# A change to a kernel

A Trainium2 kernel in raw Bass. Each change is traced through the code before it is run; then its result is given, and at the end why.

## The inputs

From the reference program:

~~~python
D_MODEL = 1024
BATCH = 1
SEQ = 512
DEPTH = 1
DEC_BATCH = 8
DEC_SEQ = 1
PAST_LEN = 4096
PAGE_SIZE = 128
D_CONV = D_MODEL
CONV_K = 31
GLA_HEADS = 4
GLA_DK = D_MODEL // 2
GLA_DV = D_MODEL
GLA_HK = GLA_DK // GLA_HEADS
GLA_HV = GLA_DV // GLA_HEADS
GLA_RANK = 16
GLA_TAU = 16.0
GLA_CHUNK = 64
D_FF = ((8 * D_MODEL // 3 + 255) // 256) * 256
N_ADA = 9
EPS = 1e-6
IN_SPLITS = (D_CONV, D_CONV, GLA_DK, GLA_DK, GLA_DV, GLA_DV, GLA_RANK, D_MODEL, D_MODEL)
N_IN = sum(IN_SPLITS)
kernel_name = 'hybrid_conformer_gla_decoder_step'
_drawn_inputs = setup_inputs
def setup_inputs(seed: int = 0) -> dict:
    key = jax.random.key(seed)
    ks = jax.random.split(key, 40)
    def nrm(k, shape, scale):
        return jax.random.normal(k, shape, dtype=jnp.float32) * scale
    def gain(k, shape):
        return 1.0 + nrm(k, shape, 0.02)
    L = DEPTH
    return {
        'x_prompt': nrm(ks[0], (BATCH, SEQ, D_MODEL), 1.0),
        'x_sample': nrm(ks[1], (DEC_BATCH, DEC_SEQ, D_MODEL), 1.0),
        'c_prompt': nrm(ks[2], (BATCH, D_MODEL), 1.0),
        'c_sample': nrm(ks[3], (DEC_BATCH, D_MODEL), 1.0),
        'state_conv': nrm(ks[4], (L, DEC_BATCH, CONV_K - 1, D_CONV), 0.5),
        'state_gla': nrm(ks[5], (L, DEC_BATCH, GLA_HEADS, GLA_HK, GLA_HV), 0.5),
        'w_ada': nrm(ks[6], (L, D_MODEL, N_ADA * D_MODEL), 0.5 * D_MODEL ** -0.5),
        'b_ada': nrm(ks[7], (L, N_ADA * D_MODEL), 0.01),
        'norm_ffn1': gain(ks[8], (L, D_MODEL)),
        'ffn1_gate': nrm(ks[9], (L, D_MODEL, D_FF), D_MODEL ** -0.5),
        'ffn1_up': nrm(ks[10], (L, D_MODEL, D_FF), D_MODEL ** -0.5),
        'ffn1_down': nrm(ks[11], (L, D_FF, D_MODEL), D_FF ** -0.5),
        'norm_mix': gain(ks[12], (L, D_MODEL)),
        'w_in': nrm(ks[13], (L, D_MODEL, N_IN), D_MODEL ** -0.5),
        'conv_w': nrm(ks[14], (L, CONV_K, D_CONV), CONV_K ** -0.5),
        'conv_b': nrm(ks[15], (L, D_CONV), 0.02),
        'conv_ln_g': gain(ks[16], (L, D_CONV)),
        'conv_ln_b': nrm(ks[17], (L, D_CONV), 0.02),
        'w_conv_out': nrm(ks[18], (L, D_CONV, D_MODEL), D_CONV ** -0.5),
        'w_alpha': nrm(ks[19], (L, GLA_RANK, GLA_DK), GLA_RANK ** -0.5),
        'b_alpha': nrm(ks[20], (L, GLA_DK), 0.1),
        'gla_norm': gain(ks[21], (L, GLA_DV)),
        'w_gla_out': nrm(ks[22], (L, GLA_DV, D_MODEL), GLA_DV ** -0.5),
        'w_out': nrm(ks[23], (L, D_MODEL, D_MODEL), D_MODEL ** -0.5),
        'norm_ffn2': gain(ks[24], (L, D_MODEL)),
        'ffn2_gate': nrm(ks[25], (L, D_MODEL, D_FF), D_MODEL ** -0.5),
        'ffn2_up': nrm(ks[26], (L, D_MODEL, D_FF), D_MODEL ** -0.5),
        'ffn2_down': nrm(ks[27], (L, D_FF, D_MODEL), D_FF ** -0.5),
        'norm_final': gain(ks[28], (D_MODEL,)),
        'w_ada_final': nrm(ks[29], (D_MODEL, 2 * D_MODEL), 0.5 * D_MODEL ** -0.5),
        'b_ada_final': nrm(ks[30], (2 * D_MODEL,), 0.01),
    }
def setup_inputs(seed=0):
    import zlib
    import numpy as np
    out = dict(_drawn_inputs(seed))
    spreads = {}
    factors = {'norm_ffn1': 8.0,
     'conv_b': 8.0,
     'conv_ln_g': 64.0,
     'conv_ln_b': 64.0,
     'gla_norm': 64.0,
     'norm_ffn2': 22.698,
     'norm_final': 7.582,
     'b_ada_final': 4.214}
    for name, (base, spread) in spreads.items():
        noise = np.random.default_rng([zlib.crc32(name.encode()), seed]).standard_normal(out[name].shape)
        drawn = base * np.exp(spread * noise) if base else spread * noise
        out[name] = __import__('jax').numpy.asarray(drawn.astype(out[name].dtype))
    for name, factor in factors.items():
        out[name] = (out[name] * factor).astype(out[name].dtype)
    return out
~~~

## The kernel

This version passes the check below. Parts that the changes do not touch are left out, as marked.

~~~python
from contextlib import ExitStack
import numpy as np
import concourse.bass as bass
from concourse import mybir
F32 = mybir.dt.float32
F32R = mybir.dt.float32r
BF16 = mybir.dt.bfloat16
U16 = mybir.dt.uint16
ALU = mybir.AluOpType
ACT = mybir.ActivationFunctionType
AX_X = mybir.AxisListType.X
P = 128
D = 1024
KT = D // P
NP = 512
NS = 8
N = NP + NS
HALF = N // 2
FF = 2816
TAPS = 31
HEADS = 4
DK = 128
DV = 256
RANK = 16
# ... lines 25 to 29 left out
GROUPS = [8, 8, 6]
W_IN = {"ca": 0, "cb": 1024, "q": 2048, "k": 2560, "v": 3072, "r": 4096, "a": 5120,
        "gc": 5136, "gg": 6160}
VECS = ["norm_ffn1", "norm_mix", "norm_ffn2", "norm_final", "conv_b", "conv_ln_g", "conv_ln_b",
        "gla_norm", "b_alpha"]
VROW = {name: 8 * j for j, name in enumerate(VECS)}
NVEC = 8 * 8 + 4
TAPS_AT = [1, 2, 1, 1, 2, 0, 1, 2, 1, 2, 2, 0]
# ... lines 38 to 44 left out
CG = 32
(SH1, SC1, GT1, SH2, SC2, GT2, SH3, SC3, GT3, SHF, SCF) = range(11)
class Lin:
    def __init__(self, base, per=0, i=None):
        self.base, self.per, self.i = base, per, i
    def __add__(self, k):
        return Lin(self.base + k, self.per, self.i)
    def half(self):
        return Lin(self.base // 2, self.per // 2, self.i)
    def value(self, mul=1, add=0):
        v = self.base * mul + add
        return v if self.i is None else self.i * (self.per * mul) + v
class Chain:
    def __init__(self, eng, sem):
        self.eng, self.sem, self.n = eng, sem, Lin(0)
# ... lines 60 to 69 left out
        self.eng.wait_ge(self.sem, self.n.value(add=-back))
# ... lines 71 to 73 left out
def bodies(eng, count, peel):
    if peel:
        yield None, 0
    with eng.Fori(0, count - peel) as i:
# ... lines 78 to 90 stand in the diff
        n += units
    return at, n
def decoder_step(nc, a, o):
    at, UNITS = plan()
    A = {k: v for k, v in a.items()}
    with ExitStack() as ctx:
        def sb(name, shape, dt=F32):
            return ctx.enter_context(nc.sbuf_tensor(name, shape, dt))
        def overlay(*views):
            out = []
            for name, shape, dt in views[:-1]:
                with nc.sbuf_tensor(name, shape, dt) as t:
                    out.append(t)
            name, shape, dt = views[-1]
            out.append(sb(name, shape, dt))
            return out
        def sem(name):
            return ctx.enter_context(nc.semaphore(name))
        raw = sb("raw", [P, 2, KT, 256])
# ... lines 110 to 116 stand in the diff
        off = 0
        for name, cols in (("E", 2 * NP), ("M", 2 * N), ("EB", N), ("QS", NP), ("SC", NP), ("KTK", NP),
# ... lines 119 to 127 left out
        work = sb("work", [P, BF])
# ... lines 129 to 137 left out
        SB = wk("SB").rearrange("p (c n) -> p c n", c=NC)
        ST = wk("ST").rearrange("p (b n) -> p b n", b=NS)
# ... lines 140 to 154 stand in the diff
        cw = sb("cw", [P, TAPS * KT])
        masks = sb("masks", [P, len(LEVELS) + 1, P], BF16)
        ident = sb("ident", [P, P])
        ones = sb("ones", [P, P])
        sel = sb("sel", [P, 10])
# ... lines 160 to 162 left out
        c_f = sb("c_f", [P, KT, CG])
        t8 = sb("t8", [P, 2, NS])
# ... lines 165 to 171 stand in the diff
        ysrow = d[0:NS, 0:2, :].rearrange("p a n -> p (a n)")[:, 0:D]
        crow = rows[0:9, 0:D]
# ... lines 174 to 180 left out
        sT = convs[:, 2 * D:].rearrange("p (t b j) -> p t b j", t=KT, b=NS)
        def ada_slot(m):
# ... lines 183 to 188 stand in the diff
        pu = [ctx.enter_context(nc.psum_tensor(f"pu{p}", [P, 2, 512], F32)) for p in range(2)]
        pg = ctx.enter_context(nc.psum_tensor("pg", [P, 4, 512], F32))
# ... lines 191 to 193 left out
        s_w0, s_raw = sem("first_raw_loaded"), [sem("raw0_loaded"), sem("raw1_loaded")]
        s_free = sem("raw_slabs_found_free")
        s_hi, s_lo, s_done = sem("w_hi_ready"), sem("w_lo_ready"), sem("unit_done")
        s_evac = [sem("even_unit_out_of_psum"), sem("odd_unit_out_of_psum")]
        s_const = sem("consts_ready")
        s_ld = {k: sem("loaded_" + k) for k in ("c", "xs", "vec", "b", "cw", "st", "wa")}
        s_x0 = [sem(f"x_chunk{c}_loaded") for c in range(4)]
        s_ts, s_tsd, s_dg, s_rb = sem("token_sums_by_act"), sem("token_sums_by_dve"), sem("rstd_diagonals_ready"), sem("rstd_spread")
# ... lines 202 to 207 stand in the diff
        s_sq, s_sqf, s_ss = sem("square_ready"), sem("square_added"), sem("sums_in_psum")
        s_root, s_rstd, s_xn = sem("root_ready"), sem("rstd_ready"), sem("x_times_rstd")
        s_hf, s_hh, s_h = sem("h_full"), sem("h_hi_ready"), sem("h_split")
        s_ln = sem("conv_tiles_added")
        s_cen = sem("conv_tile_centered")
        s_ahi, s_a, s_x = sem("hidden_hi_ready"), sem("hidden_split"), sem("x_updated")
        s_ct, s_cts, s_cst = sem("u_tails_transposed"), sem("u_tails_staged"), sem("u_tails_stored")
        s_cvt, s_cve, s_cvs = sem("state_conv_transposed"), sem("state_conv_read"), sem("sample_conv_done")
# ... lines 216 to 221 stand in the diff
        s_gt = sem("r_tanh_ready")
        s_gsp = [sem(f"gate_spilled{j}") for j in range(4)]
        s_gr = {k: sem("gate_reloaded_" + k) for k in ("r", "gc", "gg")}
        s_gd, s_ge, s_gk = sem("gla_diff_ready"), sem("gla_exp_ready"), sem("gla_v_head_ready")
# ... lines 226 to 230 left out
        s_o, s_oe = sem("gla_o_ready"), sem("gla_o_read")
# ... lines 232 to 234 left out
        s_om, s_or = sem("o_root_ready"), sem("o_rstd_ready")
# ... lines 236 to 241 left out
        w_ada, w_in = A["w_ada"][0], A["w_in"][0]
# ... lines 243 to 247 left out
        def halves(v):
            return v.rearrange("p (e n) -> p e n", e=2)
        @block.sync
        def _(sp):
# ... lines 252 to 266 left out
            def pair(n, w, c, c2=None, k=KT, r0=0):
                load(n, 0, cols(w, c, k, r0), k)
                w2, c2 = c2 if c2 is not None else (w, c + 256)
                load(n + 2, 1, cols(w2, c2, k, r0), k)
# ... lines 271 to 280 left out
            sp.dma_start(xsrow, A["x_sample"].rearrange("b t d -> (b t) d")).then_inc(s_ld["xs"], 16)
            for name in VECS:
                v = A[name] if name == "norm_final" else A[name][0]
                r = v.shape[0] // P
                sp.dma_start(vrow[VROW[name]:VROW[name] + r, :], v.rearrange("(r n) -> r n", n=P)
                             ).then_inc(s_ld["vec"], 16)
# ... lines 287 to 295 stand in the diff
            with sp.Fori(0, 2) as i:
                for j, g in enumerate(("r", "gc", "gg")):
# ... lines 298 to 310 left out
        def _(pool):
            def ada_load(m, w, c):
                pool.wait_ge(s_ad, m.value(add=-1))
                dst, s_loaded, _ = ada_slot(m)
                v = w.rearrange("(k p) n -> p k n", p=P)
                pool.dma_start(dst, v[:, :, bass.ds(c, 256)]).then_inc(s_loaded, 16)
# ... lines 317 to 361 left out
            for r in range(2):
# ... lines 363 to 374 stand in the diff
            pool.wait_ge(s_tsd, 2)
            pool.wait_ge(s_tp, 3 + KT)
            rows_st = A["state_conv"][0].rearrange("(g b) j f -> g (b j) f", g=2)
            for g in range(2):
                pool.dma_start(convs[0:120, g * D:(g + 1) * D], rows_st[g]).then_inc(s_ld["st"], 16)
# ... lines 380 to 386 stand in the diff
            pool.wait_ge(s_cts, 1)
            pool.dma_start(o["conv_p"][0, 0], flat(sg[:])[0:TAPS - 1, 0:D]).then_inc(s_cst, 16)
            pool.dma_start(o["conv_s"][0, :, TAPS - 2, :], flat(sg[:])[TAPS - 1:TAPS - 1 + NS, 0:D]
                           ).then_inc(s_cst, 16)
# ... lines 391 to 398 stand in the diff
                    pool.dma_start(ST, st_in[h + 1]).then_inc(s_st, 16)
            pool.wait_ge(s_oe, 2 * HEADS)
# ... lines 401 to 406 left out
            pool.wait_ge(s_h, 3 * KT)
# ... lines 408 to 413 stand in the diff
        def _(pe):
            mm = nc.tensor.matmul
            def weights_and_psum(n, p):
                pe.wait_ge(s_lo, n.value(add=1))
                if n.i is not None or n.base >= 2:
                    pe.wait_ge(s_evac[p], n.half().value())
            def unit(n, p, hi, lo, k_tiles=KT, ready=None, done=1):
                weights_and_psum(n, p)
                for k in range(k_tiles):
                    if ready is not None:
                        s, v, first = ready
                        if k == 0 and first > 1:
                            pe.wait_ge(s, v + first)
                        elif k >= first or k == 0:
                            pe.wait_ge(s, v + k + 1)
                    for j, (w, m) in enumerate(((w_hi, hi), (w_hi, lo), (w_lo, hi))):
                        for e in range(2):
                            last = mm(pu[p][:, e, 0:HALF], w[p][:, k, :], m[:, k, e * HALF:(e + 1) * HALF],
                                      start=(k == 0 and j == 0), stop=(k == k_tiles - 1 and j == 2))
                last.then_inc(s_done, done)
            def unit_pair(n, hi, lo, s, v, between=None):
                for p in range(2):
                    weights_and_psum(n + p, p)
                for k in range(KT):
# ... lines 438 to 440 left out
                    for p in range(2):
# ... lines 442 to 445 left out
                        if k == KT - 1:
                            last.then_inc(s_done, 1)
            def ada(m):
                slot = m.base % 2
                src, s_loaded, v = ada_slot(m)
                pe.wait_ge(s_ar, m.value(add=-1))
# ... lines 452 to 462 stand in the diff
                    pe.wait_ge(s_mod, m.value(add=-1))
                pe.wait_ge(s_ar, m.value(1, 1))
                for e in range(2):
                    last = mm(pg[:, slot, 10 * e:10 * e + 10], rows_a[:, slot, e * P:(e + 1) * P], sel[:],
                              start=True, stop=True)
                last.then_inc(s_at, 1)
            def sums(src, ps=pg, start=True, stop=True):
                for e in range(2):
                    last = mm(ps[:, e, 0:HALF], ones[:], src[:, e * HALF:(e + 1) * HALF],
                              start=start, stop=stop)
                return last
# ... lines 474 to 478 left out
            def first_ada(i):
                if i >= 2:
                    pe.wait_ge(s_ar, i - 1)
                src, s_loaded, v = first_slot(i)
# ... lines 483 to 532 left out
            def rest(k):
                if k in (2, 4):
                    two_slabs(k + 2)
                if k == 6:
                    pe.wait_ge(s_const, CONSTS)
                    pe.wait_ge(s_ld["cw"], 32)
                    pe.wait_ge(s_mod, ADA0)
                    for g in range(2):
                        last = nc.tensor.transpose(pg[:, 1, 160 + g * 124:160 + g * 124 + 124], cwrow[:, g, :],
                                                   ident[0:124, 0:124])
# ... lines 543 to 549 stand in the diff
                            ada(Lin(m + c // 2, 2, i))
                            ada(Lin(m + c // 2 + 1, 2, i))
# ... lines 552 to 554 left out
                for g in range(3):
                    n0 = at[f"up{which}_{g}"]
# ... lines 557 to 562 stand in the diff
                            ada_part(c, ADA_UP[g] + 2 * k, i)
                    a0 = HIDDEN0 + (which - 1) * (FF // P) + sum(GROUPS[:g])
                    with pe.Fori(0, 2) as i:
                        for c in range(4):
                            unit(Lin(at[f"down{which}_{g}"] + c, 4, i), c % 2, f_hi, f_lo, GROUPS[g],
# ... lines 568 to 577 stand in the diff
                for t in range(t0, t0 + 4):
                    if t >= 4:
                        pe.wait_ge(s_cve, t - 3)
                    transpose_state(t)
            def transpose_state(t):
                for g in range(2):
                    last = nc.tensor.transpose(pg[:, t % 4, g * 120:(g + 1) * 120],
                                               convs[0:120, g * D + t * P:g * D + (t + 1) * P], ident[0:120, 0:120])
                last.then_inc(s_cvt, 1)
# ... lines 587 to 607 stand in the diff
                last.then_inc(s_ct, 1)
# ... lines 609 to 616 stand in the diff
                for e in range(2):
                    last = mm(pg[:, b + e, 0:HALF], walpha[:, h * DK:(h + 1) * DK],
# ... lines 619 to 703 left out
            with pe.Fori(0, 2) as i:
                for hh in range(2):
                    h = Lin(hh, 2, i)
                    for s in range(6):
# ... lines 708 to 724 left out
                        if s == 5:
                            sample_o_rows(h)
                            gram(h, 6)
                            gram(h, 7, tile(qk, h.value(2)))
                            sample_o(h)
# ... lines 730 to 738 stand in the diff
                if h == 1:
                    pe.wait_ge(s_rstd, 3)
                if h >= 2:
                    pe.wait_ge(s_or, h - 1)
                for e in range(2):
                    for t in range(2):
# ... lines 745 to 752 stand in the diff
                o_sums(c)
            with pe.Fori(0, 1) as i:
                for c in range(4):
                    unit(Lin(at["yconv"] + 4 + c, 4, i), c % 2, h_hi, h_lo)
            for name, hi, lo, s, v in (("ygla", o_hi, o_lo, s_osp, 0),
                                       ("out", h_hi, h_lo, s_mp, 0)):
                with pe.Fori(0, 2) as i:
# ... lines 760 to 765 stand in the diff
            for t in range(KT):
                last = nc.tensor.transpose(pu[0][0:NS, t // 4, (t % 4) * P:(t % 4 + 1) * P], x[:, t, NP:N], ident[:])
# ... lines 768 to 776 left out
        def _(act):
            af = nc.scalar.activation
# ... lines 779 to 785 left out
            def step(n, more=True):
                act.wait_ge(s_done, n.value(1, 1))
                if more:
                    c = n.base % 4
                    split_hi(n + 2, c % 2, ((c + 2) // 2) % 2)
            def first_rows(i):
                slot = i % 2
                if i >= 2:
                    act.wait_ge(s_at, i - 1)
                act.wait_ge(s_ad, i + 1)
                nc.scalar.copy(rows_a[:, slot], pg[:, 2 + slot, 0:256]).then_inc(s_ar, 1)
            def ada_rows(m):
                slot = m.base % 2
                if m.i is not None or m.base >= 2:
# ... lines 800 to 805 stand in the diff
                if t.i is not None or t.base >= 2:
                    act.wait_ge(s_sqf, t.value(add=KT * (q - 1) - 1))
                if s is not None:
                    act.wait_ge(s, t.value(add=v + 1))
                af(sg[:, t.base % 2, :], tile(src, t.value()), ACT.Square).then_inc(s_sq, 1)
# ... lines 811 to 855 left out
            for t in range(0, KT, 2):
# ... lines 857 to 867 left out
                for k in (t, t + 1):
                    act.wait_ge(s_hf, k + 1)
# ... lines 870 to 876 stand in the diff
                    n0 = at[f"up{which}_{g}"]
                    a0 = (which - 1) * (FF // P) + sum(GROUPS[:g])
# ... lines 879 to 898 left out
                    else:
                        with act.Fori(0, 2) as i:
                            for c in range(4):
                                step(Lin(n0 + c, 4, i))
# ... lines 903 to 911 stand in the diff
                    step(n)
                    if c < 2:
                        if i is not None:
                            act.wait_ge(s_evac[c], n.half().value())
                        af(halves(sg[:, c, :]), psum(c), ACT.Sigmoid).then_inc(s_evac[c], 1)
                    elif i is None:
                        for t in range(4 * (c - 2), 4 * (c - 2) + 4):
                            act.wait_ge(s_cvt, t + 1)
                            nc.scalar.copy(sT[:, t, :, 0:TAPS - 1],
                                           pg[:, t % 4, 0:240].rearrange("p (b j) -> p b j", b=NS)
                                           ).then_inc(s_cve, 1)
# ... lines 923 to 938 stand in the diff
                af(halves(lb[:, h, :]), pg[:, b:b + 2, 0:HALF], ACT.Identity,
                   bias=vt[:, VROW["b_alpha"] + h:VROW["b_alpha"] + h + 1]).then_inc(s_z, 1)
# ... lines 941 to 994 left out
            with act.Fori(0, 2) as i:
                for hh in range(2):
                    h = Lin(hh, 2, i)
                    for s in range(6):
# ... lines 999 to 1018 left out
                        if s == 5:
# ... lines 1020 to 1022 left out
                            dst = qk[:, bass.ds(h.value(2), 2), :]
# ... lines 1024 to 1033 left out
            def o_squares(h):
                af(work_t[:, 2 * h:2 * h + 2, :], qk[:, 2 * h:2 * h + 2, :], ACT.Square).then_inc(s_osq, 1)
            def o_root(h):
                b = 2 * ((h + 1) % 2)
                act.wait_ge(s_os, h + 1)
                af(halves(lb[:, h, :]), pg[:, b:b + 2, 0:HALF], ACT.Ln, scale=1 / DV, bias=eps[:]).then_inc(s_ol, 1)
                act.wait_ge(s_ol, h + 1)
# ... lines 1041 to 1047 stand in the diff
            o_root(0)
            act.preload_act_table_set(SILU)
            for t in range(KT):
                act.wait_ge(s_xn, 2 * KT + t + 1)
                af(d[:, t, :], d[:, t, :], ACT.Silu, scale=vt[:, VROW["conv_ln_g"] + t:VROW["conv_ln_g"] + t + 1],
                   bias=vt[:, VROW["conv_ln_b"] + t:VROW["conv_ln_b"] + t + 1]).then_inc(s_hf, 1)
# ... lines 1054 to 1076 left out
            with act.Fori(0, 2) as i:
                for c in range(4):
                    step(Lin(at["ygla"] + c, 4, i))
                    act.wait_ge(s_mf, i * 4 + (c + 1))
                    nc.scalar.copy(tile(h_hi, i * 4 + c), sg[:, c % 2, :]).then_inc(s_mh, 1)
            for i, k in bodies(act, 2, 1):
                for c in range(4):
# ... lines 1084 to 1090 stand in the diff
                act.wait_ge(s_xn, 4 * KT + t + 1)
                af(x[:, t, 0:NP], sg[:, t % 2, 0:NP], ACT.Identity, bias=mod[:, 8 * SHF + t, 0:1],
                   scale=mod[:, 8 * SCF + t, 0:1]).then_inc(s_yn, 1)
            act.wait_ge(s_yt, 1)
            nc.scalar.copy(ysrow.rearrange("p (e n) -> p e n", e=2), pu[0][0:NS, :, :]).then_inc(s_yse, 1)
        @block.vector
        def _(dve):
            V = nc.vector
            chain = Chain(dve, s_dv)
            conv = Chain(dve, s_cv)
# ... lines 1101 to 1108 left out
            def step(n, more=True):
                dve.wait_ge(s_done, n.value(1, 1))
                if more:
                    c = n.base % 4
                    split_lo(n + 2, c % 2, ((c + 2) // 2) % 2)
# ... lines 1114 to 1119 left out
            def first_out(i):
                m = FIRST[i]
                dve.wait_ge(s_at, i + 1)
                bias = vt[:, NVEC + 2 * m:NVEC + 2 * m + 2].unsqueeze(2).to_broadcast([P, 2, 10])
# ... lines 1124 to 1131 left out
            def ada_out(m):
                dve.wait_ge(s_at, m.value(1, 1))
                bias = vt[:, bass.ds(m.value(2, NVEC), 2)].unsqueeze(2).to_broadcast([P, 2, 10])
# ... lines 1135 to 1140 stand in the diff
            def gate_of(j):
                dve.wait_ge(s_mod, 4 * j + 4)
                chain.link(V.tensor_scalar(part(j), part(j), 0.5, None, ALU.mult))
            def add_square(q, t):
                dve.wait_ge(s_sq, t.value(add=KT * (q - 1) + 1))
# ... lines 1146 to 1214 left out
            def residual(n, m, gt):
# ... lines 1216 to 1222 left out
                V.tensor_tensor(t8[:, p, :], ps[:, 1, NP - HALF:HALF], g(1, 9), ALU.mult).then_inc(s_evac[p], 1)
                dve.wait_ge(s_evac[p], n.half().value(1, 1))
                V.tensor_tensor(tile(x, m, NP, N), tile(x, m, NP, N), t8[:, p, :], ALU.add).then_inc(s_x, 1)
            def last_residual(n, m, gt, more=True):
                dve.wait_ge(s_done, n.value(1, 1))
                residual(n, m, gt)
# ... lines 1229 to 1234 stand in the diff
                dve.wait_ge(s_tp, 2 + t)
                V.tensor_copy(x[:, t, 0:NP], pu[t % 4 // 2][:, 1, :]).then_inc(s_td, 1)
# ... lines 1237 to 1280 left out
            dve.wait_ge(s_tp, 4 + KT)
# ... lines 1282 to 1288 stand in the diff
                for g in range(3):
                    n0 = at[f"up{which}_{g}"]
                    a1 = a0 + sum(GROUPS[:g])
# ... lines 1292 to 1327 left out
            ffn(1, GT1)
# ... lines 1329 to 1336 stand in the diff
                for t in (2 * pair, 2 * pair + 1):
                    conv.mark(V.tensor_scalar(d[:, t, 0:NP], u[:, t, 0:NP], cw[:, t:t + 1],
# ... lines 1339 to 1358 left out
            for p in range(2):
                dve.wait_ge(s_evac[p], (at["conv"] + 2) // 2 + 1)
            conv_first(0)
            with dve.Fori(0, 3) as i:
# ... lines 1363 to 1378 stand in the diff
                for t in range(KT):
                    chain.mark(V.tensor_tensor(sT[:, t], sT[:, t], taps[:, t:t + 1, :].to_broadcast([P, NS, TAPS]),
# ... lines 1381 to 1461 left out
            with dve.Fori(0, 2) as i:
                conv.loop(i, 46)
                chain.loop(i, 5)
                for hh in range(2):
                    h = Lin(hh, 2, i)
                    for s in range(6):
# ... lines 1468 to 1531 left out
                        done, more = sum(TAPS_AT[:c]), sum(TAPS_AT[:c + 1])
# ... lines 1533 to 1548 left out
            def centered(t):
                V.tensor_tensor(d[:, t, :], d[:, t, :], sg[:, 3, :], ALU.subtract).then_inc(s_cen, 1)
            def scaled(t):
# ... lines 1552 to 1557 stand in the diff
            scaled(1)
            for t in range(KT):
# ... lines 1560 to 1562 left out
                V.tensor_tensor(h_lo[:, t, :], d[:, t, :], h_hi[:, t, :].bitcast(F32), ALU.subtract).then_inc(s_h, 1)
# ... lines 1564 to 1585 left out
            o_rstd(0)
# ... lines 1587 to 1592 stand in the diff
            o_gated(Lin(0), 0)
# ... lines 1594 to 1625 left out
            for i, k in bodies(dve, 2, 1):
                for c in range(4):
# ... lines 1628 to 1635 left out
                    if i is not None or c:
# ... lines 1637 to 1642 stand in the diff
_INS = ["x_prompt", "x_sample", "c_prompt", "c_sample", "state_conv", "state_gla", "w_ada", "b_ada", "norm_ffn1",
# ... lines 1644 to 1658 left out
~~~

## The check

Each version is built for the chip and then run in the instruction-level simulator with its race detector on. The run must end, and the outputs must be finite and agree with the reference within bounds. A version can fail by a data race, a semaphore race, a deadlock, NaN or inf, wrong values, a read of memory that it has not written, or a refusal by the build. The simulator fills memory that was never written with NaN and refuses most reads of bytes that still belong to an earlier tile.

## Change 1, to the kernel above

~~~diff
--- before.py
+++ after.py
@@ -78,13 +78,14 @@
         yield i, peel
 ADA0 = 8
 ADA_SLABS = NADA // 2
+LATE0 = 32
 FIRST = [4, 0, 5, 1, 6, 2, 7, 3]
 ADA_UP = [ADA0, ADA0 + GROUPS[0] + 4, ADA0 + GROUPS[0] + GROUPS[1] + 8]
 ADA_DOWN = [ADA_UP[g] + GROUPS[g] for g in range(3)]
 def plan():
     at, n = {}, 0
     for name, units in ([(f"{w}1_{g}", u) for g in range(3) for w, u in (("up", GROUPS[g] * 2), ("down", 8))]
-                        + [("conv", 16), ("alr", 4), ("qk", 8), ("v", 8), ("gates", 24),
+                        + [("conv", 16), ("qk", 8), ("v", 8), ("gates", 24),
                            ("yconv", 8), ("ygla", 8), ("out", 8)]
                         + [(f"{w}2_{g}", u) for g in range(3) for w, u in (("up", GROUPS[g] * 2), ("down", 8))]):
         at[name] = n
@@ -110,7 +111,7 @@
         w_hi = [sb(f"w_hi{p}", [P, KT, P], F32R) for p in range(2)]
         w_lo = [sb(f"w_lo{p}", [P, KT, P], F32R) for p in range(2)]
         h_hi = sb("h_hi", [P, KT, N], F32R)
-        h_lo = sb("h_lo", [P, KT, N], F32R)
+        raw_h, h_lo = overlay(("raw_h", [P, 2, KT, 256], F32), ("h_lo", [P, KT, N], F32R))
         x = sb("x", [P, KT, N])
         BF = 2 * KT * N
         lay = {}
@@ -140,15 +141,15 @@
         raw_w = work[:, 0:4 * KT * 256].rearrange("p (s k n) -> p s k n", s=4, k=KT)
         work_t = work[:].rearrange("p (t n) -> p t n", t=2 * KT)
         t_gg, t_gc = work_t[:, 0:KT, :], work_t[:, KT:, :]
-        qk = sb("qk", [P, KT, N])
-        xtok, convs, vtok, ytok, o_lo = overlay(
-            ("xtok", [P, 4, D], F32), ("convs", [P, 2 * D + KT * NS * TAPS], F32),
+        raw_q, qk = overlay(("raw_q", [P, 2, KT, 256], F32), ("qk", [P, KT, N], F32))
+        raw_v, xtok, convs, vtok, ytok, o_lo = overlay(
+            ("raw_v", [P, 2, KT, 256], F32), ("xtok", [P, 4, D], F32), ("convs", [P, 2 * D + KT * NS * TAPS], F32),
             ("vtok", [P, NC, D], F32), ("ytok", [P, 4, D], F32), ("o_lo", [P, KT, N], F32R))
         rows, o_hi, u = overlay(("rows", [P, 2 * D + 4 * P], F32), ("o_hi", [P, KT, N], F32R),
                                 ("u", [P, KT, UP], F32))
         raw_a, d = overlay(("raw_a", [P, 2, KT, 256], F32), ("d", [P, KT, N], F32))
         lb = sb("lb", [P, HEADS, N])
-        rows_a = lb[:, 0:2, 0:256]
+        rows_a, rows_l = lb[:, 0:2, 0:256], lb[:, 2:4, 0:NP]
         sg = sb("sg", [P, 4, N])
         mod = sb("mod", [P, NADA, 10])
         vt = sb("vt", [P, NVEC + NADA])
@@ -165,7 +166,8 @@
         hs = sb("hs", [P, KT, NS])
         ks8 = sb("ks8", [NS, DK])
         tsum, troot, tw = (sb(f"token_{n}", [P, 5]) for n in ("sums", "root", "work"))
-        walpha, alr = work[0:RANK, 0:HEADS * DK], work[0:RANK, HEADS * DK:HEADS * DK + N]
+        walpha, alr = work[:, 0:HEADS * DK], work[:, HEADS * DK:HEADS * DK + N]
+        wa = sb("wa", [P, KT, CG])
         x_rows = x[0:NS, 0:4, :].rearrange("p a n -> p (a n)")
         vs, km = x_rows[:, 0:D], x_rows[:, D:2 * D].rearrange("p (b n) -> p b n", b=NS)
         x_rows_d = nc.dram_tensor("x_rows_d", [NS, 4 * N], F32, kind="Internal").ap()
@@ -183,6 +185,7 @@
             slot = m.base % 2
             loads = (m + (-ADA0 - slot)).half() + (ADA0 + 5) // 6 + 1
             return raw_a[:, slot], s_araw[slot], loads.value(16)
+        LATE = [((raw_a, "a1"), (raw_q, "q")), ((raw_v, "v2"), (raw_h, "h")), ((raw_a, "a3"), (raw_v, "v3"))]
         def first_slot(i):
             slot = i % 6
             return raw_a[:, slot] if slot < 2 else raw_w[:, slot - 2], s_araw[slot], 16 * (i // 6 + 1)
@@ -202,6 +205,8 @@
         s_tp, s_te, s_td = sem("start_transposed"), sem("start_read_by_act"), sem("start_read_by_dve")
         s_cf = sem("c_cleared")
         s_araw = [sem(f"ada_raw{j}_loaded") for j in range(6)]
+        s_late = {k: sem("late_slabs_loaded_" + k) for k in ("a1", "q", "v2", "h", "a3", "v3")}
+        s_lb, s_lr, s_lt = sem("late_rows_in_psum"), sem("late_rows_ready"), sem("late_rows_transposed")
         s_ad = sem("ada_rows_in_psum")
         s_ar, s_at, s_mod = sem("ada_rows_ready"), sem("ada_rows_transposed"), sem("modulation_ready")
         s_scale = sem("first_scales_ready")
@@ -216,6 +221,8 @@
         s_cv = sem("conv_step")
         s_cpy = sem("state_conv_copied")
         s_xsp, s_xr = sem("x_rows_spilled"), sem("x_rows_restored")
+        s_wz, s_wa = sem("w_a_cleared"), sem("w_a_loaded")
+        s_ao, s_alr = sem("a_rows_in_psum"), sem("a_rows_ready")
         s_lg, s_z, s_az = sem("logits_ready"), sem("z_ready"), sem("abs_z_ready")
         s_l, s_b = sem("log1p_ready"), sem("b_ready")
         s_vt, s_v = sem("v_transposed"), sem("vtok_ready")
@@ -287,9 +294,11 @@
             sp.dma_start(brow[0:72, :], A["b_ada"][0].rearrange("(r n) -> r n", n=P)).then_inc(s_ld["b"], 16)
             sp.dma_start(brow[72:88, :], A["b_ada_final"].rearrange("(r n) -> r n", n=P)).then_inc(s_ld["b"], 16)
             ffn(1)
+            sp.wait_ge(s_wz, 1)
+            sp.dma_start(wa[:, :, 0:RANK], w_in[:, W_IN["a"]:W_IN["a"] + RANK].rearrange("(k p) n -> p k n", p=P)
+                         ).then_inc(s_wa, 16)
             with sp.Fori(0, 4) as i:
                 pair(Lin(at["conv"], 4, i), w_in, i * 256 + W_IN["cb"], (w_in, i * 256 + W_IN["ca"]))
-            pair(Lin(at["alr"]), w_in, W_IN["a"], (w_in, W_IN["a"]))
             for name, w, c in (("qk", w_in, W_IN["q"]), ("v", w_in, W_IN["v"])):
                 with sp.Fori(0, 2) as i:
                     pair(Lin(at[name], 4, i), w, i * 512 + c)
@@ -363,12 +372,19 @@
                 nc.gpsimd.affine_select(out=sel_o[:, r, :], in_=sel_o[:, r, :], compare_op=ALU.not_equal, fill=1.0,
                                         base=-4 * r, pattern=[[-CG - 1, 4]], channel_multiplier=1).then_inc(s_const, 1)
             assert n + 5 == CONSTS
-            with pool.Fori(0, (36 - ADA0) // 2) as i:
+            with pool.Fori(0, (LATE0 - ADA0) // 2) as i:
                 for j in range(2):
                     ada_load(Lin(ADA0 + j, 2, i), w_ada, i * 512 + 256 * (ADA0 + j))
-            with pool.Fori(0, 4) as i:
+            def late_load(stage, two):
+                dst, name = LATE[stage][two]
                 for j in range(2):
-                    ada_load(Lin(36 + j, 2, i), A["w_ada_final"], i * 512 + 256 * j)
+                    m = LATE0 + 4 * stage + 2 * two + j
+                    w, c = (w_ada, 256 * m) if m < 36 else (A["w_ada_final"], 256 * (m - 36))
+                    pool.dma_start(dst[:, j], w[:, c:c + 256].rearrange("(k p) n -> p k n", p=P)
+                                   ).then_inc(s_late[name], 16)
+            late_load(0, 1)
+            pool.wait_ge(s_ad, LATE0)
+            late_load(0, 0)
             pool.dma_start(o["conv_s"][0, :, 0:TAPS - 2, :], A["state_conv"][0, :, 1:TAPS - 1, :]
                            ).then_inc(s_cpy, 16)
             pool.wait_ge(s_ts, 3)
@@ -380,7 +396,10 @@
             st_in = A["state_gla"][0].rearrange("b h k v -> h k b v")
             st_out = o["gla_s"][0].rearrange("b h k v -> h k b v")
             pool.wait_ge(s_done, at["conv"])
-            pool.dma_start(walpha, A["w_alpha"][0]).then_inc(s_ld["wa"], 16)
+            nc.gpsimd.memset(walpha, 0.0).then_inc(s_wz, 1)
+            pool.wait_ge(s_wz, 2)
+            for g in range(4):
+                pool.dma_start(walpha[CG * g:CG * g + RANK, :], A["w_alpha"][0]).then_inc(s_ld["wa"], 16)
             pool.dma_start(ST, st_in[0]).then_inc(s_st, 16)
             pool.wait_ge(s_x, 3 * KT)
             pool.dma_start(x_rows_d, x_rows).then_inc(s_xsp, 16)
@@ -391,8 +410,14 @@
             for h in range(HEADS):
                 pool.wait_ge(s_S, 4 * h + 4)
                 pool.dma_start(o["gla_p"][0, 0, h], SB[:, 3, :]).then_inc(s_So, 16)
+                if h + 1 == HEADS:
+                    pool.wait_ge(s_gk, HEADS)
+                    late_load(1, 0)
                 pool.wait_ge(s_oe, 2 * h + 1)
                 pool.dma_start(st_out[h], ST).then_inc(s_sto, 16)
+                if h + 1 == HEADS:
+                    pool.wait_ge(s_done, at["yconv"])
+                    late_load(1, 1)
                 pool.wait_ge(s_So, 16 * (h + 1))
                 pool.wait_ge(s_sto, 16 * (h + 1))
                 if h + 1 < HEADS:
@@ -408,6 +433,9 @@
             pool.dma_start(d[:], back[0]).then_inc(s_gr["r"], 16)
             pool.wait_ge(s_os, HEADS)
             pool.dma_start(t_gg, back[2]).then_inc(s_gr["gg"], 16)
+            pool.wait_ge(s_done, at["out"])
+            late_load(2, 0)
+            late_load(2, 1)
             pool.wait_ge(s_cst, 32)
             pool.wait_ge(s_cpy, 16)
         @block.tensor
@@ -452,11 +480,27 @@
                 pe.wait_ge(s_loaded, v)
                 ada_rows_of(src, slot).then_inc(s_ad, 1)
             def ada_rows_of(src, slot):
+                return slab_rows(src, 2 + slot, 0)
+            def slab_rows(src, bank, c):
                 for k in range(KT):
                     g = k % 4
-                    last = mm(pg[CG * g:CG * (g + 1), 2 + slot, 0:256], c_f[:, k, :], src[:, k, :],
+                    last = mm(pg[CG * g:CG * (g + 1), bank, c:c + 256], c_f[:, k, :], src[:, k, :],
                               start=(k < 4), stop=(k >= 4), tile_position=(0, CG * g))
                 return last
+            def late_slabs(stage):
+                for two in range(2):
+                    src, name = LATE[stage][two]
+                    pe.wait_ge(s_late[name], 32)
+                    for j in range(2):
+                        last = slab_rows(src[:, j], 2 + two, 256 * j)
+                    last.then_inc(s_lb, 1)
+            def late_transposes(stage):
+                pe.wait_ge(s_mod, LATE0 + 4 * stage)
+                pe.wait_ge(s_lr, 2 * stage + 2)
+                for j in range(8):
+                    last = mm(pg[:, 0, HALF + 10 * j:HALF + 10 * j + 10], rows_l[:, j // 4, j % 4 * P:(j % 4 + 1) * P],
+                              sel[:], start=True, stop=True)
+                last.then_inc(s_lt, 1)
             def ada_transpose(m):
                 slot = m.base % 2
                 if m.i is not None or m.base >= 2:
@@ -543,7 +587,7 @@
                     last.then_inc(s_tp, 1)
             def ffn(which):
                 def ada_part(c, m, i):
-                    if which == 1:
+                    if which == 1 and m < LATE0:
                         if m == ADA0 and i is None and c == 2:
                             pe.wait_ge(s_td, 7)
                         if c % 4 == 0:
@@ -557,6 +601,8 @@
                     for i, k in bodies(pe, GROUPS[g] // 2, g == 0):
                         if g == 0 and i is None:
                             unit_pair(Lin(n0), h_hi, h_lo, s_h, (which - 1) * 3 * KT, rest if which == 1 else None)
+                            if which == 2:
+                                late_transposes(2)
                         for c in range(4):
                             if g or i is not None or c >= 2:
                                 unit(Lin(n0 + 4 * k + c, 4, i), c % 2, h_hi, h_lo)
@@ -568,10 +614,10 @@
                                  ready=(s_a, a0, GROUPS[g] - 1) if c == 0 else None)
                             ada_part(c, ADA_DOWN[g], i)
             ffn(1)
-            pe.wait_ge(s_mod, ADA_SLABS - 2)
+            pe.wait_ge(s_mod, LATE0)
             norm_sums(1)
-            ada(Lin(ADA_SLABS - 2))
-            ada(Lin(ADA_SLABS - 1))
+            pe.wait_ge(s_ar, LATE0)
+            late_slabs(0)
             def state_transposes(t0):
                 pe.wait_ge(s_ld["st"], 32)
                 pe.wait_ge(s_rstd, 2)
@@ -587,21 +633,28 @@
             for i, k in bodies(pe, 4, 1):
                 if i is None:
                     unit_pair(Lin(at["conv"]), h_hi, h_lo, s_h, KT)
-                    pe.wait_ge(s_rstd, 2)
-                    ada_transpose(Lin(ADA_SLABS - 2))
-                    ada_transpose(Lin(ADA_SLABS - 1))
-                    pe.wait_ge(s_mod, ADA_SLABS)
+                    late_transposes(0)
+                    pe.wait_ge(s_mod, LATE0 + 4)
                 for c in range(4):
                     if i is not None or c >= 2:
                         unit(Lin(at["conv"] + 4 * k + c, 4, i), c % 2, h_hi, h_lo)
                     if i is None and c >= 2:
                         state_transposes(4 * (c - 2))
-            n = at["alr"]
-            pe.wait_ge(s_evac[1], n // 2)
-            unit(Lin(n), 0, h_hi, h_lo, done=4)
+            def a_rows():
+                pe.wait_ge(s_wa, 16)
+                pe.wait_ge(s_cve, KT)
+                for r in range(2):
+                    for j, m in enumerate((h_hi, h_lo)):
+                        for e in range(2):
+                            for g in range(4):
+                                last = mm(pg[CG * g:CG * (g + 1), 2 + e, 0:HALF], wa[:, 4 * r + g, :],
+                                          m[:, 4 * r + g, e * HALF:(e + 1) * HALF].bitcast(F32), start=(r == 0 and j == 0),
+                                          stop=(r == 1 and j == 1), tile_position=(0, CG * g))
+                last.then_inc(s_ao, 1)
+            a_rows()
             def u_tails():
-                pe.wait_ge(s_cve, KT)
-                pe.wait_ge(s_evac[1], at["alr"] // 2)
+                for p in range(2):
+                    pe.wait_ge(s_evac[p], at["qk"] // 2)
                 for t in range(KT):
                     last = nc.tensor.transpose(pg[0:TAPS - 1 + NS, t // 4, (t % 4) * P:(t % 4 + 1) * P],
                                                u[:, t, NP:UP], ident[:])
@@ -609,8 +662,8 @@
             def logits(h):
                 b = 2 * (h % 2)
                 if h == 0:
-                    pe.wait_ge(s_evac[0], at["alr"] // 2 + 2)
-                    pe.wait_ge(s_ld["wa"], 16)
+                    pe.wait_ge(s_alr, 1)
+                    pe.wait_ge(s_ld["wa"], 16 * 4)
                     pe.wait_ge(s_cts, 1)
                 elif h >= 2:
                     pe.wait_ge(s_z, h - 1)
@@ -730,9 +783,11 @@
                             prompt_o(h)
             pe.wait_ge(s_ln, 2)
             sums(sg[:, 2, :]).then_inc(s_ss, 1)
+            pe.wait_ge(s_oe, 2 * HEADS)
+            late_slabs(1)
             for t in range(KT):
                 pe.wait_ge(s_sq, KT + t + 1)
-                sums(sg[:, t % 2, :], start=(t == 0), stop=(t == KT - 1)).then_inc(s_sqf, 1)
+                sums(sg[:, t % 3, :], start=(t == 0), stop=(t == KT - 1)).then_inc(s_sqf, 1)
             def o_sums(h):
                 b = 2 * ((h + 1) % 2)
                 pe.wait_ge(s_osq, h + 1)
@@ -745,8 +800,10 @@
                         last = mm(pg[:, b + e, 0:HALF], ones[:],
                                   work_t[:, 2 * h + t, e * HALF:(e + 1) * HALF], start=(t == 0), stop=(t == 1))
                 last.then_inc(s_os, 1)
+            pe.wait_ge(s_lr, 4)
             o_sums(0)
             unit_pair(Lin(at["yconv"]), h_hi, h_lo, s_h, 2 * KT)
+            late_transposes(1)
             o_sums(1)
             for c in range(2, 4):
                 unit(Lin(at["yconv"] + c), c % 2, h_hi, h_lo)
@@ -760,6 +817,8 @@
                     for c in range(4):
                         unit(Lin(at[name] + c, 4, i), c % 2, hi, lo, ready=(s, v, 1) if c == 0 else None)
             norm_sums(3)
+            pe.wait_ge(s_or, HEADS)
+            late_slabs(2)
             ffn(2)
             norm_sums(4)
             pe.wait_ge(s_ys, 1)
@@ -800,6 +859,9 @@
                     act.wait_ge(s_at, m.value(add=-1))
                 act.wait_ge(s_ad, m.value(1, 1))
                 nc.scalar.copy(rows_a[:, slot], pg[:, 2 + slot, 0:256]).then_inc(s_ar, 1)
+            def late_rows(stage, two):
+                act.wait_ge(s_lb, 2 * stage + two + 1)
+                nc.scalar.copy(rows_l[:, two], pg[:, 2 + two, :]).then_inc(s_lr, 1)
             def psum(p):
                 return pu[p][:, :, 0:HALF]
             def square(q, t, src, s=None, v=0):
@@ -870,7 +932,7 @@
                     nc.scalar.copy(h_hi[:, k, 0:NP], sg[:, k % 2, 0:NP]).then_inc(s_hh, 1)
             def ffn(which):
                 def ada_part(c, m, i):
-                    if which == 1 and c % 4 == 0:
+                    if which == 1 and m < LATE0 and c % 4 == 0:
                         ada_rows(Lin(m + c // 2, 2, i))
                         ada_rows(Lin(m + c // 2 + 1, 2, i))
                 for g in range(3):
@@ -903,9 +965,9 @@
                                 ada_part(c, ADA_DOWN[g], i)
             ffn(1)
             rstd(1, SIGMOID)
-            ada_rows(Lin(ADA_SLABS - 2))
-            ada_rows(Lin(ADA_SLABS - 1))
+            late_rows(0, 0)
             modulate(1, SC2, SH2)
+            late_rows(0, 1)
             def conv_units(i, n0, per):
                 for c in range(4):
                     n = Lin(n0 + c, per, i)
@@ -923,16 +985,8 @@
             conv_units(None, at["conv"], 0)
             with act.Fori(0, 3) as i:
                 conv_units(i, at["conv"] + 4, 4)
-            n = at["alr"]
-            act.wait_ge(s_done, n + 1)
-            for e in (1, 0):
-                nc.scalar.copy(alr[:, e * HALF:(e + 1) * HALF], pu[0][0:RANK, e, 0:HALF]).then_inc(s_evac[e], 2)
-            for c in range(2):
-                act.wait_ge(s_raw[1], Lin(n).half().half().value(16, 16))
-                act.sem_inc(s_hi, 1)
-            for c in range(2, 4):
-                act.wait_ge(s_lo, n + c + 1)
-                step(Lin(n + c))
+            act.wait_ge(s_ao, 1)
+            nc.scalar.copy(halves(alr), pg[:, 2:4, 0:HALF]).then_inc(s_alr, 1)
             def z_out(h):
                 act.wait_ge(s_lg, h + 1)
                 b = 2 * (h % 2)
@@ -1041,7 +1095,10 @@
                 af(lb[:, h, :], lb[:, h, :], ACT.Exp, scale=-0.5).then_inc(s_om, 1)
             o_squares(0)
             for t in range(KT):
-                square(2, Lin(t), d, s_cen)
+                if t >= 3:
+                    act.wait_ge(s_sqf, KT + t - 2)
+                act.wait_ge(s_cen, t + 1)
+                af(sg[:, t % 3, :], d[:, t, :], ACT.Square).then_inc(s_sq, 1)
             act.wait_ge(s_sqf, 2 * KT)
             chain.link(af(halves(sg[:, 3, :]), pg[:, 0:2, 0:HALF], ACT.Ln, scale=1 / D, bias=eps[:]))
             af(sg[:, 3, :], sg[:, 3, :], ACT.Exp, scale=-0.5).then_inc(s_root, 1)
@@ -1084,7 +1141,9 @@
                     step(Lin(at["out"] + 4 * k + c, 4, i))
                     square(3, Lin(4 * k + c, 4, i), x, s_x, 3 * KT)
             rstd(3, SILU)
+            late_rows(2, 0)
             modulate(3, SC3, SH3)
+            late_rows(2, 1)
             ffn(2)
             rstd(4, None)
             for t in range(KT):
@@ -1135,6 +1194,13 @@
                 V.tensor_tensor(mod[:, bass.ds(m.value(2), 2), :],
                                 pg[:, m.base % 2, 0:20].rearrange("p (t c) -> p t c", t=2), bias, ALU.add
                                 ).then_inc(s_mod, 1)
+            def late_out(stage):
+                m = LATE0 + 4 * stage
+                dve.wait_ge(s_lt, stage + 1)
+                bias = vt[:, NVEC + 2 * m:NVEC + 2 * m + 8].unsqueeze(2).to_broadcast([P, 8, 10])
+                V.tensor_tensor(mod[:, 2 * m:2 * m + 8, :],
+                                pg[:, 0, HALF:HALF + 80].rearrange("p (t c) -> p t c", t=8), bias, ALU.add
+                                ).then_inc(s_mod, 4)
             def scale_of(j, gain):
                 dve.wait_ge(s_mod, 4 * j + 4)
                 chain.link(V.scalar_tensor_tensor(part(j), part(j), 1.0, vec(VROW[gain]), ALU.add, ALU.mult))
@@ -1229,6 +1295,7 @@
                 if more:
                     step(n)
             V.memset(c_f[:], 0.0).then_inc(s_cf, 1)
+            V.memset(wa[:], 0.0).then_inc(s_wz, 1)
             V.memset(t8[:], 0.0).then_inc(s_a, HIDDEN0)
             V.memset(tsum[:], 1.0).then_inc(s_cf, 1)
             def first_copy(t):
@@ -1282,7 +1349,7 @@
             V.tensor_copy(cw[:], pg[:, 1, 160:160 + TAPS * KT]).then_inc(s_td, 1)
             def ffn(which, gt):
                 def ada_part(c, m, i):
-                    if which == 1 and c % 4 == 2:
+                    if which == 1 and m < LATE0 and c % 4 == 2:
                         ada_out(Lin(m + c // 2 - 1, 2, i))
                         ada_out(Lin(m + c // 2, 2, i))
                 a0 = (which - 1) * (FF // P)
@@ -1329,8 +1396,7 @@
             scale_of(SC2, "norm_mix")
             gate_of(GT2)
             modulate(1, SC2, SH2)
-            ada_out(Lin(ADA_SLABS - 2))
-            ada_out(Lin(ADA_SLABS - 1))
+            late_out(0)
             chain.link(V.memset(u[:, :, 0:TAPS - 1], 0.0))
             V.memset(SC, 0.0)
             def conv_first(pair):
@@ -1363,16 +1429,9 @@
                 conv.loop(i, 20)
                 conv_units(i, at["conv"] + 4, 4, i * 2 + 2, taps=True)
             conv.end(3)
-            n = at["alr"]
-            for c in range(2):
-                dve.wait_ge(s_raw[1], Lin(n).half().half().value(16, 16))
-                dve.wait_ge(s_hi, n + 3 + c)
-                dve.sem_inc(s_lo, 1)
-            for c in range(2, 4):
-                step(Lin(n + c))
             def sample_conv():
-                dve.wait_ge(s_evac[0], at["alr"] // 2)
-                dve.wait_ge(s_evac[1], at["alr"] // 2)
+                dve.wait_ge(s_evac[0], at["qk"] // 2)
+                dve.wait_ge(s_evac[1], at["qk"] // 2)
                 dve.wait_ge(s_cve, KT)
                 chain.link(V.tensor_copy(sT[:, :, :, TAPS - 1], u[:, :, UP - NS:UP]))
                 taps = cw[:].rearrange("p (j t) -> p t j", t=KT)
@@ -1552,6 +1611,9 @@
                 V.tensor_tensor(d[:, t, :], d[:, t, :], sg[:, 3, :], ALU.mult).then_inc(s_xn, 1)
             for t in range(KT):
                 centered(t)
+            for two in range(2):
+                dve.wait_ge(s_lb, two + 3)
+                V.tensor_copy(rows_l[:, two], pg[:, 2 + two, :]).then_inc(s_lr, 1)
             rstd(3)
             dve.wait_ge(s_rstd, 3)
             scaled(0)
@@ -1587,6 +1649,7 @@
             dve.wait_ge(s_gr["gc"], 16)
             yconv_unit(Lin(0))
             yconv_unit(Lin(1))
+            late_out(1)
             o_rstd(1)
             dve.wait_ge(s_or, 2)
             dve.wait_ge(s_gr["r"], 16)
@@ -1637,6 +1700,7 @@
                         add_square(3, Lin(4 * k + c - 1, 4, i))
             scale_of(SC3, "norm_ffn2")
             modulate(3, SC3, SH3)
+            late_out(2)
             ffn(2, GT3)
             scale_of(SCF, "norm_final")
             modulate(4, SCF, SHF, final=True)
~~~

### Trace

1. The diff, in order:
   - `plan()` drops `alr`, and `LATE0 = 32` is new.
   - Overlays: `raw_h`/`h_lo`, `raw_q`/`qk`, and `raw_v` with `vtok`, `o_lo` and others. `rows_l = lb[:, 2:4, 0:512]`, `walpha`/`alr` take 128 partitions, `wa` is new.
   - New semaphores: `s_late` (six), `s_lb`, `s_lr`, `s_lt`, `s_wz`, `s_wa`, `s_ao`, `s_alr`.
   - SP: loads `wa` and drops the `alr` pair.
   - Pool: the ada loop stops at slab 32, six `late_load` calls are added, `walpha` is cleared and loaded four times.
   - PE: `slab_rows`, `late_slabs` (banks 2, 3), `late_transposes` (bank 0, columns 260 to 339), `a_rows` (banks 2, 3), changed waits in `u_tails` and `logits`, square sums from `sg[:, t % 3]`.
   - ACT: `late_rows`, one `alr` copy, three rotating square slots.
   - DVE: `wa` memset, `late_out`, and two copies into `rows_l` in stage 1.

2. Slab counts. `GROUPS = [8, 8, 6]` gives `ADA_UP = [8, 20, 32]` and `ADA_DOWN = [16, 28, 38]`. With `m < LATE0`, the parts handled are 8-15, 16-19, 20-27 and 28-31. Pool runs 12 trips of two, slabs 8 to 31. The late stages handle 32-35, 36-39 and 40-43, each adding 4 to `s_mod`: 36, 40, 44. Indices: stage 0 is `GT3` (8), stage 1 `SHF` (9), stage 2 `SCF` (10). `scale_of(SC3)` needs 32, a gate at 8 needs 36, and `scale_of(SCF)` needs 44. All are reached before use.

3. Does `wa` hold written bytes? DVE clears all of it with `s_wz` 1, and SP waits for that before loading columns 0-15. The Pool memset is the second increment and comes only after `s_done >= at["conv"]`, which needs DVE's splits, queued after its memset. So the first wait cannot be met by the wrong increment. Columns 16-31 stay zero. `a_rows` then writes all four 32-partition strips, and both `alr` and `walpha` are defined on 128 partitions. `logits` waits `s_alr` 1 and `s_ld["wa"]` 64, four DMAs of 16. Pool waits `s_wz` 2 before its loads. This holds.

4. Banks around `a_rows`. Are banks 2 and 3 free? `pe.wait_ge(s_cve, KT)` says that all state transposes have been read. `u_tails` drops that wait but follows `a_rows` on the same queue. `logits(0)` waits for `s_alr`, so bank 2 is read before `logits(1)`. With the `alr` units gone, both evacuations at `at["qk"] // 2` cover all 16 conv units.

5. Stage 0. Pool loads `raw_a` after `s_ad >= 32`, when every ring slab has been multiplied. PE waits `s_ar` 32 before overwriting banks 2 and 3. `late_rows(0, 0)` follows `rstd(1, ...)` on ACT, so `s_lr` 2 comes after ACT's read of the sums in bank 0, and `late_transposes(0)` may write there. Then `pe.wait_ge(s_mod, LATE0 + 4)` stands before the state transposes, which use bank 0 from `t = 0`. That wait orders `late_out(0)`'s read before the next write of the bank. DVE writes `d` only after `late_out(0)`, hence after `raw_a` was read.

6. Stage 1 memory. `raw_h` is loaded once `s_done >= at["yconv"]`, so the matmuls on the old `h_lo` are finished. DVE waits `s_lb` 3 and 4 before its row copies, and these precede the new `h_lo` and `o_lo` writes. `raw_v` waits `s_gk` 4; the lines showing the last `vtok` reader are left out, so nothing is found there. `rows_l` is read by `late_transposes(1)` before `o_sums(2)`, and `o_root(2)` needs `s_os` 3, so rewriting `lb[:, 2]` is ordered.

7. Can stage 1 deadlock? PE needs `s_oe` 8 and the two loads. Pool's loads depend on `s_S`, `s_gk` 4, `s_oe` 7 and `s_done`, none of them behind this PE point in the printed lines. DVE centers eight tiles and only then waits `s_lb`. ACT's square 3 waits `s_sqf` 9, from PE after `late_slabs(1)`. No cycle appears.

8. Stage 1 in PSUM. Banks 2 and 3: `pe.wait_ge(s_lr, 4)` precedes `o_sums(0)`, whose `b = 2 * (1 % 2) = 2`. That closes these two banks. Bank 0 before the transposes: the yconv pair depends on `s_h`, downstream of ACT's Ln over banks 0 and 1, so that read is over.

9. Bank 0 after the transposes. PE issues `late_transposes(1)` (columns 260 to 339 of bank 0), then at once `o_sums(1)`. There `b = 2 * (2 % 2) = 0`, so its `e = 0` matmuls write `pg[:, 0, 0:260]`. DVE's `late_out(1)` waits `s_lt` 2 and reads `pg[:, 0, 260:340]`. What keeps the read ahead of the `o_sums(1)` write? Its waits are `s_osq` 2 and `s_rstd` 3; there is none on `s_mod` 40.

10. Could `s_osq` 2 supply the order? `o_squares(1)` runs on ACT at a line left out. After `late_out(1)`, DVE's next calls are `o_rstd(1)` and its wait `s_or` 2, downstream of the o root and thus of `o_sums(1)` itself. An ACT wait on that later work would close a cycle. Earlier DVE events, such as the evacuations of yconv 0 and 1, come before `late_out(1)` and prove nothing about it. Only `s_mod` 40 could order it, and the printed waits of `o_sums` do not test it.

11. Do disjoint columns excuse the pair? The Trainium skill's PSUM page says that a TensorE write and a VectorE read of one bank in one quadrant at the same time raise `PSUM_COLLISION`, whatever the columns. Both accesses cover all four quadrants of bank 0. ACT's `o_root(1)` read of bank 0 has the same gap against `late_out(1)`. Stage 0's `s_mod` wait has no counterpart here.

12. Stage 2: `raw_a` and `raw_v` load after `s_done >= at["out"]`, past the ygla reads. Rows go to `lb[:, 2:4]` after `s_or` 4, and bank 0 has no further printed writer until `norm_sums(4)`. Square slot 2 in `sg` is reused only after the mean's `s_ss`, through `s_cen`.

13. Weighing: counts, overlays and the `wa` path close. The open pair is `late_out(1)`'s read of bank 0 against the `o_sums(1)` write. A check that compares accesses by bank and by semaphore order should report it as unordered; one that compares bytes only would miss it. The forecast is a PSUM bank conflict.

Verdict before the run: it fails with a data race (chance of passing: 24 in 100).

### Result

The version failed with a data race.

~~~text
PsumBankConflict: PSUM bank conflict (core 0): DVE READ(pg) and the earlier PE WRITE(pg) both use PSUM bank 4, partitions 0-31, and nothing orders them: the earlier instruction is PE instruction #6841 and engine DVE is only synchronized with PE instructions through #6839.
Prior Instruction I-5325 :  PE Matmult out=[dt.float32@pg_set:[[2048, 128], [1, 260]]] in=[dt.float32@work_set+1560:[[8320, 128], [1, 260]], dt.float32@ones_set:[[128, 128], [1, 128]]] start_tensor_calc=False stop_tensor_calc=True tile_size=(128, 128) tile_position=(0, 0) 
Current Instruction I-13311 : DVE TensorTensor out=[dt.float32@mod_set+720:[[880, 128], [1, 80]]] in=[dt.float32@pg_set+260:[[2048, 128], [1, 80]], dt.float32@vt_set+140:[[156, 128], [1, 8], [0, 10]]] op=AluOpType.add  update:S[modulation_ready]+=4
~~~

## Trying a fix

Step 9 found it. PE instruction #6841 is the `o_sums(1)` write of 260 columns (`work_set+1560`, tile 3); the DVE read at `pg_set+260` into `mod_set+720` is `late_out(1)`. A repair needs `s_mod` 40 before `o_sums(1)`; stage 2 has ordered writers.

~~~diff
--- before.py
+++ after.py
@@ -805,4 +805,5 @@
             unit_pair(Lin(at["yconv"]), h_hi, h_lo, s_h, 2 * KT)
             late_transposes(1)
+            pe.wait_ge(s_mod, LATE0 + 8)
             o_sums(1)
             for c in range(2, 4):
~~~

Only `late_out(1)` raises `s_mod` from 36 to 40, so its read finishes before the bank is written, and the ACT read after `s_os` 2 is ordered too. DVE reaches it after yconv units 0 and 1, both issued before the wait. A deadlock remains possible if a left-out ACT line puts `o_root(1)` ahead of the split that unit 1 needs, and stage 2 has not yet been run; both seem unlikely. Chance of passing: 84 in 100.

The patched version passed the check.

The run confirms that waiting for `s_mod` 40 orders the pair and closes no cycle; the patched version was not run on a chip. The patch cures the fault and keeps the whole change. It gives up the overlap of `o_sums(1)` with DVE's work on yconv units 0 and 1 and `late_out(1)`. The same wait in `o_sums` under `if h == 1:` would serve equally. The cause's remark on stage 2 rests in part on the left-out body of `norm_sums`.

## Why change 1 failed

Two engines on one PSUM bank and quadrant need an order, whatever columns they use; the Trainium skill's PSUM page states this. Before the change no modulation result lay in bank 0 at this point: the last slabs were transposed in the conv phase, and `pe.wait_ge(s_mod, ADA_SLABS)` followed them. The page measures wrong data and status 1004 on trn2 when such accesses overlap, so a run on a chip can end that way.

The trace in hindsight. Step 9 decided it, with steps 10 and 11 excluding `s_osq` and the disjoint columns. Step 6 on the last `vtok` reader, step 10 on `o_squares(1)` and step 12 on bank 0 and `sg` slot 2 rested wholly or partly on left-out lines. The passing run reports no fault for steps 6 and 12; for step 10 the message itself shows that `s_osq` 2 gave no order. The doubt whether the checker compares banks or bytes is settled: banks.

To carry over. When a small result is placed in spare columns of a PSUM bank already in rotation, check that its write and its read are each ordered against every access by another engine to the same bank and quadrants, reads included, as disjoint columns give no protection. Here the next matmul into the bank had to wait for the small result's reader.
